# A change to a kernel

A Trainium2 kernel in raw Bass. Each change is traced through the code before it is run; then its result is given, and at the end why.

## The inputs

From the reference program:

~~~python
D_MODEL = 1024
BATCH = 1
SEQ = 256
DEPTH = 2
HEAD_DIM = 64
N_HEADS = D_MODEL // HEAD_DIM
N_KV_GROUPS = 2
HEADS_PER_GROUP = N_HEADS // N_KV_GROUPS
KV_DIM = N_KV_GROUPS * HEAD_DIM
CMP_BLOCK = 32
CMP_STRIDE = 16
CMP_HIDDEN = 256
SEL_BLOCK = 64
N_SELECT = 16
WINDOW = 512
Q_BLOCK = 128
SEL_FORCE = 100.0
ROPE_THETA = 10000.0
SCALE = HEAD_DIM ** -0.5
LRU_WIDTH = D_MODEL
LRU_HEADS = 16
LRU_BLOCK = LRU_WIDTH // LRU_HEADS
LRU_C = 8.0
CONV_WIDTH = 4
SSM_INNER = D_MODEL
SSM_HEAD_DIM = 64
SSM_HEADS = SSM_INNER // SSM_HEAD_DIM
SSM_GROUPS = 2
SSM_STATE = 128
SSM_CHUNK = 128
SSM_CONV_DIM = SSM_INNER + 2 * SSM_GROUPS * SSM_STATE
PEER_HEADS = 8
PEER_KEYS = 128
PEER_EXPERTS = PEER_KEYS * PEER_KEYS
PEER_QUERY_DIM = 256
PEER_HALF = PEER_QUERY_DIM // 2
PEER_TOPK = 16
PEER_CHUNK = 128
N_BRANCH = 3
IN_COLS = sum(IN_SIZES)
EPS = 1e-6
NEG = -1e30
kernel_name = 'hybrid_nsa_rglru_ssd_peer'
~~~

The reference program's inputs, by name, type and shape:

~~~text
x: float32 [1, 256, 1024]
positions: int32 [1, 256]
mix_norm_g: float32 [2, 1024]
w_in: float32 [2, 1024, 9536]
q_norm_g: float32 [2, 64]
k_norm_g: float32 [2, 64]
cmp_pe_k: float32 [2, 32, 64]
cmp_pe_v: float32 [2, 32, 64]
cmp_k_w1: float32 [2, 2048, 256]
cmp_k_w2: float32 [2, 256, 64]
cmp_v_w1: float32 [2, 2048, 256]
cmp_v_w2: float32 [2, 256, 64]
lru_conv_w: float32 [2, 4, 1024]
lru_conv_b: float32 [2, 1024]
lru_w_r: float32 [2, 16, 64, 64]
lru_b_r: float32 [2, 1024]
lru_w_i: float32 [2, 16, 64, 64]
lru_b_i: float32 [2, 1024]
lru_lambda: float32 [2, 1024]
ssm_conv_w: float32 [2, 4, 1536]
ssm_conv_b: float32 [2, 1536]
ssm_dt_bias: float32 [2, 16]
ssm_a_log: float32 [2, 16]
ssm_d: float32 [2, 16]
ssm_norm_g: float32 [2, 1024]
w_branch: float32 [2, 3, 1024, 1024]
w_out: float32 [2, 1024, 1024]
ffn_norm_g: float32 [2, 1024]
peer_w_q: float32 [2, 1024, 2048]
peer_sub_keys: float32 [2, 8, 2, 128, 128]
peer_u: float32 [2, 16384, 1024]
peer_v: float32 [2, 16384, 1024]
~~~

## The kernel

This version passes the check below. Parts that the changes do not touch are left out, as marked.

~~~python
from contextlib import ExitStack
import numpy as np
import concourse.bass as bass
from concourse import mybir
ALU = mybir.AluOpType
ACT = mybir.ActivationFunctionType
F32 = mybir.dt.float32
I32 = mybir.dt.int32
U32 = mybir.dt.uint32
F32R = mybir.dt.float32r
BF16 = mybir.dt.bfloat16
AX = mybir.AxisListType.X
P = 128
D = 1024
S = 256
L = 2
NT = S // P
KT = D // P
DH = 64
G = 2
NP = 8
NCMP = 15
CROWS = 31
CHAT = (slice(0, 31), slice(32, 63))
# ... lines 25 to 31 left out
SH = 16
PH = 8
TOPK = 16
NKEY = 128
# ... lines 36 to 57 left out
VEC = _at
LRU_W = 2 * KT * P
W2 = 2 * 2 * DH
SMALL = VEC + LRU_W + W2
ROW_DTB, ROW_ALOG, ROW_D, ROW_QG, ROW_KG, ROWS = 0, 16, 32, 48, 112, 176
C_ID, C_UP, C_STRICT, C_CAUSAL, C_CMPB, C_CMPM, C_INV, C_IOTA, C_HEAD, CONSTS = (
# ... lines 64 to 73 left out
TAIL = 3
EARLY = 62
GB = 4
EXPERT_SMALL = 4 * (2 * XR * D + 2 * 512 + 2 * 2 * GB * P + 5 * S)
PER_LAYER = {
# ... lines 79 to 89 left out
    "gates_taken_act": 64, "gates_taken_dve": 64, "hT_high": 4, "hT_taken": 4, "h_normed": 4, "h_root": 2,
    "h_turned": 4, "k_root": 2, "k_squares": 2, "k_turned_by_position": 2, "key_scores": 8, "key_scores_taken": 8,
    "kvT_taken": 2, "kv_turned": 2, "lru_conv": 2, "lru_exp": 2, "lru_gate_multiplied": 8, "lru_gate_taken": 4,
    "lru_gated": 1, "lru_gelu": 1, "lru_half_done": 2, "lru_log_a": 2, "lru_one_minus_a2": 2, "lru_root": 2,
    "lru_split": 1, "merge_sigmoid": 3, "merged_split": 4, "norm_gain_loaded": 16, "norm_root": 2, "one_hots": 64,
# ... lines 95 to 106 stand in the diff
    k, j = np.arange(P)[:, None], np.arange(P)[None, :]
    c[:, C_ID:C_ID + P] = k == j
    c[:, C_UP:C_UP + P] = k <= j
    c[:, C_STRICT:C_STRICT + P] = k > j
# ... lines 111 to 117 left out
    c[:, C_IOTA:C_IOTA + NKEY] = np.arange(NKEY)
# ... lines 119 to 122 left out
        self.eng, self.sem, self.n = eng, sem, 0
# ... lines 124 to 128 left out
    def link(self, ins):
        self.add(ins)
        self.settle()
# ... lines 132 to 135 left out
def trunk(nc, x_in, pos_tok, pos_row, const, wstream, small, rows, mix_row, ffn_row, subkeys, xstream, out):
    V, A, PE, PO = nc.vector, nc.scalar, nc.tensor, nc.gpsimd
    with ExitStack() as ctx:
        def sb(name, shape, dt=F32, where=ctx):
            return where.enter_context(nc.sbuf_tensor(name, shape, dt))
        def sem(name):
            return ctx.enter_context(nc.semaphore(name))
        bank = [ctx.enter_context(nc.psum_tensor(f"bank{i}", [P, 512], F32)) for i in range(8)]
        cst = sb("cst", [P, CONSTS])
        ident = cst[:, C_ID:C_ID + P]
        upper = cst[:, C_UP:C_UP + P]
        strict = cst[:, C_STRICT:C_STRICT + P]
        x = sb("x", [P, NT, D])
# ... lines 149 to 165 stand in the diff
        s_dve, s_act, s_pool = sem("dve_chain"), sem("act_chain"), sem("pool_chain")
        s_hi, s_lo = sem("weight_hi"), sem("weight_lo")
        s_proj, s_evac = sem("unit_multiplied"), sem("unit_taken")
# ... lines 169 to 172 left out
        s_ssq, s_nrm, s_nt, s_ntev = sem("norm_root"), sem("x_normed"), sem("x_turned"), sem("xT_taken")
        s_kr, s_krt = sem("k_squares"), sem("k_root")
        s_qr, s_qrt = sem("q_squares"), sem("q_root")
        s_sp, s_spe = sem("softplus_in"), sem("softplus_exp")
# ... lines 177 to 190 left out
        s_sc, s_sctk, s_max, s_exp = sem("scores"), sem("scores_taken"), sem("row_max"), sem("row_exp")
# ... lines 192 to 195 left out
        s_ea, s_adt, s_sd, s_sde = sem("exp_a"), sem("adt"), sem("ssd_sums"), sem("ssd_sums_exp")
        s_xt, s_xtev, s_xd = sem("xs_turned"), sem("xs_taken"), sem("x_times_dt")
        s_cb, s_cbm, s_au = sem("cb"), sem("cb_masked"), sem("adt_upper")
        s_seg, s_dec, s_m = sem("segsum"), sem("decay"), sem("cb_times_decay")
        s_yd, s_ydtk = sem("ssd_y"), sem("ssd_y_taken")
        s_s0, s_s0ev, s_yo, s_yotk = sem("state"), sem("state_taken"), sem("y_off"), sem("y_off_taken")
        s_zy, s_zrt, s_zn, s_zt, s_ztev = (sem("gated_y"), sem("gated_root"), sem("gated_normed"),
                                           sem("gated_turned"), sem("gatedT_taken"))
        s_zsilu = sem("z_silu")
        s_mgs, s_mrg, s_xout = sem("merge_sigmoid"), sem("merged"), sem("x_mixed")
        s_hrow = sem("ffn_row_loaded")
        s_hrt, s_hn, s_ht, s_htev = sem("h_root"), sem("h_normed"), sem("h_turned"), sem("hT_taken")
# ... lines 208 to 212 left out
        s_xu, s_uev, s_gated = sem("expert_unit_multiplied"), sem("expert_gelu"), sem("expert_gated")
# ... lines 214 to 217 left out
        s_phi, s_plo, s_xffn = sem("probs_hi"), sem("probs_lo"), sem("x_ffn")
        s_store = sem("stored")
        dch, ach = Chain(V, s_dve), Chain(A, s_act)
        programs = []
        def layer_programs(layer):
# ... lines 223 to 226 left out
            def past(s):
                return layer * PER_LAYER[s.name]
# ... lines 229 to 236 left out
            def load(sp, u):
                if u >= RING + FIRST:
                    sp.wait_ge(s_proj, past(s_proj) + u - RING + 1)
                elif layer:
                    sp.wait_ge(s_xu, past(s_xu))
# ... lines 242 to 260 left out
            def split_hi(act, u):
                if u >= PIECES:
                    return
                arrived(act, u)
                if nth(u) >= HIS + FIRST:
                    act.wait_ge(s_proj, past(s_proj) + piece(nth(u) - HIS) + 1)
                w, hi, _ = parts(u)
                A.activation(hi, w, ACT.Copy).then_inc(s_hi, 1)
# ... lines 269 to 282 left out
            def token_half(pe, u, t, src, o, cols=256, merging=False):
                w = is_split(pe, u)
                for k in range(KT):
                    if merging and k % 2 == 0:
                        pe.wait_ge(s_op, past(s_op) + k // 2 + 1)
                    mm = three_passes(o, [a[:, k, t * P:(t + 1) * P] for a in src], [a[:, k, 0:cols] for a in w],
                                      k == 0, k == KT - 1)
                return mm
# ... lines 291 to 308 left out
            with mix:
# ... lines 310 to 317 left out
                smw = sb("smw", [P, SMALL], F32, mix)
# ... lines 319 to 341 left out
                normed = big[:, 0:NT * D].rearrange("p (t d) -> p t d", t=NT)
                scr_a, scr_b = big[:, 2048:3072], big[:, 3072:4096]
                scr_act = big[:, 4096:5120]
                gain = big[:, 3072:4096]
# ... lines 346 to 356 left out
                with mid:
# ... lines 358 to 403 left out
                    BU, OU = 2 * BR0, 2 * OUT0
# ... lines 405 to 424 left out
                    SUMS, XS, BTOK, TAKEN = 38, 39, 43, 48
# ... lines 426 to 429 left out
                    def gains(sp):
                        sp.dma_start(gain, mix_row[layer].partition_broadcast(P)).then_inc(s_gain, 16)
# ... lines 432 to 449 stand in the diff
                            sp.dma_start(pr[:], pos_row.partition_broadcast(P)).then_inc(s_in, 16)
# ... lines 451 to 454 left out
                    def mixer_tensor(pe):
                        def turned(t):
                            for h in range(2):
                                pe.wait_ge(s_nrm, past(s_nrm) + 2 * t + h + 1)
                                for j in range(4):
# ... lines 460 to 468 stand in the diff
                                pe.wait_ge(s_ntev, past(s_ntev) + 1)
# ... lines 470 to 479 left out
                        token_half(pe, 1, 0, feat, bank[1][:, 0:256])
                        pe.wait_ge(s_ntev, past(s_ntev) + 4)
                        for u in range(FIRST):
                            token_half(pe, u, 1, feat, bank[u][:, 256:512]).then_inc(s_proj, 1)
# ... lines 484 to 486 left out
                        def unit(u):
                            room(place(u))
                            if u == 2 * KV1 + 1:
                                feature_half(pe, u, 0, feat, bank_of(place(u))[:, 0:S]).then_inc(s_proj, 1)
# ... lines 491 to 494 left out
                        def half_unit(u, f):
                            if f == 0:
                                room(place(u))
                            mm = feature_half(pe, u, f, feat, bank_of(place(u))[:, f * S:(f + 1) * S])
                            if f:
                                mm.then_inc(s_proj, 1)
# ... lines 501 to 528 left out
                        def hidden(half):
                            w1 = []
                            for j, u in enumerate(W1_HALVES[half]):
                                pe.wait_ge(s_blk, past(s_blk) + 2 * half + j + 1)
                                arrived(pe, u)
                                w1.append(ring[:, u % RING].rearrange("p (l c) -> p l c", l=8))
                            for r in range(8):
                                for j in range(2):
                                    mm = PE.matmul(bank[7][CHAT[j], 0:S],
                                                   shifted[:, j, half, r, half:half + CROWS], w1[j][:, r, :],
                                                   start=(half == 0 and r == 0), stop=(half == 1 and r == 7))
                                    if r == 7:
                                        mm.then_inc(s_proj, 1)
# ... lines 542 to 561 left out
                        for g in range(G):
                            for k in range(2):
                                mm = PE.matmul(bank[6][0:8 * NCMP, (2 + g) * DH:(3 + g) * DH],
                                               chV[:, k, g].rearrange("p r c -> p (r c)"), w2[:, 1, k, :],
                                               start=(k == 0), stop=(k == 1))
                        mm.then_inc(s_co, 1)
# ... lines 568 to 570 left out
                        PE.transpose(bank[7][:, 0:NCMP], ck[:], ident[0:NCMP, 0:NCMP]).then_inc(s_ckt, 1)
# ... lines 572 to 574 left out
                        def cmp_scores(t):
# ... lines 576 to 583 left out
                            mm.then_inc(s_cs, 1)
# ... lines 585 to 662 left out
                        for n in range(1, len(units) + 1):
# ... lines 664 to 670 left out
                            elif n == SUMS_AT:
                                room(SUMS)
                                for c in range(NT):
                                    PE.matmul(bank_of(SUMS)[:, 2 * c * SH:(2 * c + 1) * SH], upper, adt[:, c, :], start=True, stop=True)
                                    mm = PE.matmul(bank_of(SUMS)[:, (2 * c + 1) * SH:(2 * c + 2) * SH], strict, adt[:, c, :],
                                                   start=True, stop=True)
                                mm.then_inc(s_sd, 1)
# ... lines 678 to 687 left out
                            if n == NP:
# ... lines 689 to 693 left out
                                feature_half(pe, u, 1, feat, bank_of(place(u))[:, S:2 * S]).then_inc(s_proj, 1)
# ... lines 695 to 702 left out
                        for c in range(NT):
                            for g in range(G):
                                mm = PE.matmul(bank[7][:, (2 * c + g) * P:(2 * c + g + 1) * P],
                                               xbcC[:, 8 + g, c * P:(c + 1) * P], xbcC[:, 10 + g, c * P:(c + 1) * P],
                                               start=True, stop=True)
                        mm.then_inc(s_cb, 1)
# ... lines 709 to 714 left out
                        def segsum(n):
# ... lines 716 to 720 left out
                        def ssd_y(n):
# ... lines 722 to 728 left out
                            for j in range(4):
                                h = 4 * q + j
                                mm = PE.matmul(bank[4 + g][:, (h % 8) * DH:(h % 8 + 1) * DH], dec[:, n % 2, j, :],
                                               xdt[:, c, h * DH:(h + 1) * DH], start=True, stop=True)
                            mm.then_inc(s_yd, 1)
# ... lines 734 to 742 left out
                        for n in range(9):
# ... lines 744 to 752 left out
                            if n:
                                ssd_y(n - 1)
                        pe.wait_ge(s_evac, past(s_evac) + TAKEN)
                        for g in range(G):
                            PE.matmul(bank[g][:], xbcC[:, 10 + g, P:S], s0[:, g, :], start=True, stop=True).then_inc(s_yo, 1)
# ... lines 758 to 769 left out
                        for n in range(8, 12):
# ... lines 771 to 777 stand in the diff
                                act.wait_ge(s_xffn, past(s_xffn) - 2 * NT + 2 * t + 2)
                            else:
                                act.wait_ge(s_xin[t], 16)
                            ach.link(A.activation(scr_act[:], x[:, t, :], ACT.Square, accum_out=st[:, t:t + 1]))
                            A.activation(st[:, 2 + t:3 + t], st[:, t:t + 1], ACT.Sqrt, bias=eps[:], scale=1 / D).then_inc(s_ssq, 1)
# ... lines 783 to 785 left out
                            elif layer == 0:
                                split_hi(act, 1)
                            for h in range(2):
                                act.wait_ge(s_nt, past(s_nt) + 2 * t + h + 1)
                                A.activation(featH[:, 4 * h:4 * h + 4, t * P:(t + 1) * P],
                                             bank[4 + 2 * t + h][:].rearrange("p (f s) -> p f s", f=4), ACT.Copy).then_inc(s_fh, 1)
                            if layer == 0 and t == 0:
                                act.wait_ge(s_firstb, 16)
# ... lines 794 to 800 stand in the diff
                            A.activation(dst, bank_of(place(u))[:].rearrange("p (f s) -> p f s", f=2),
                                         ACT.Copy).then_inc(s_evac, 1)
                        def next_hi(u):
                            split_hi(act, piece(nth(u) + HIS))
# ... lines 805 to 819 left out
                        act.wait_ge(s_proj, past(s_proj) + 2 * KV1 + 2)
# ... lines 821 to 826 left out
                        for n in range(4):
                            take(2 * Q0 + n, tok_q[:, :, 256 * n:256 * (n + 1)])
                            next_hi(2 * Q0 + n)
                            if n == 0:
                                for t in range(NT):
                                    act.wait_ge(s_kr, past(s_kr) + t + 1)
                                    A.activation(st[:, 8 + 6 * t:14 + 6 * t], st[:, 8 + 6 * t:14 + 6 * t], ACT.Sqrt,
                                                 scale=1 / DH).then_inc(s_krt, 1)
# ... lines 835 to 840 left out
                        for n in range(2):
                            take(LX + n, lxT[:, 2 * n:2 * n + 2, PAD:])
                            if n == 0:
                                next_hi(LX + n)
                                for t in range(NT):
                                    act.wait_ge(s_qr, past(s_qr) + t + 1)
                                    A.activation(st[:, 20 + 16 * t:36 + 16 * t], st[:, 20 + 16 * t:36 + 16 * t], ACT.Sqrt,
                                                 scale=1 / DH).then_inc(s_qrt, 1)
# ... lines 849 to 867 left out
                        act.wait_ge(s_proj, past(s_proj) + UNSPLIT[3] + 1)
# ... lines 869 to 882 left out
                        A.activation(kst[:, 0:2], kst[:, 0:2], ACT.Sqrt, scale=1 / DH).then_inc(s_ckrt, 1)
# ... lines 884 to 887 left out
                        def exps(n):
# ... lines 889 to 891 left out
                            for j in range(4):
                                e = A.activation(sc[:, n % 2, j, 0:nk], sc[:, n % 2, j, 0:nk], ACT.Exp,
                                                 bias=rst[:, n % 2, 0, j:j + 1], accum_out=rst[:, n % 2, 1, j:j + 1])
# ... lines 895 to 915 left out
                        def lru_exp(half):
                            act.wait_ge(s_la, past(s_la) + half + 1)
# ... lines 918 to 1005 left out
                        for n in range(4):
                            t, h = n // 2, n % 2
                            act.wait_ge(s_zy, past(s_zy) + n + 1)
                            ach.link(A.activation(zsq[:], tok_z[:, t, h * 512:(h + 1) * 512], ACT.Square,
                                                  accum_out=st[:, 8 + n:9 + n]))
                            A.activation(st[:, 12 + n:13 + n], st[:, 8 + n:9 + n], ACT.Sqrt, bias=eps[:],
                                         scale=2 / D).then_inc(s_zrt, 1)
# ... lines 1013 to 1035 left out
                    if layer == 0:
# ... lines 1037 to 1041 left out
                        pt, ptf = rope_sb("pt", [NT], I32), rope_sb("ptf", [NT])
                        pr, prf = rope_sb("pr", [S], I32), rope_sb("prf", [S])
# ... lines 1044 to 1051 stand in the diff
                            dch.link(V.tensor_tensor(ang[:], over(ptf[:], HALF),
                                                     times(cst[:, C_INV:C_INV + HALF], NT), ALU.mult))
# ... lines 1054 to 1061 left out
                            dch.link(V.scalar_tensor_tensor(arg, turn_n[:], -PI_B, arg, ALU.mult, ALU.add))
                            dch.link(V.scalar_tensor_tensor(arg, turn_n[:], -PI_C, arg, ALU.mult, ALU.add))
# ... lines 1064 to 1083 stand in the diff
                                at = (slice(None), slice(4 * h, 4 * h + 4), slice(t * P, (t + 1) * P))
                                dve.wait_ge(s_fh, past(s_fh) + 2 * t + h + 1)
                                V.tensor_tensor(featL[at], bank[4 + 2 * t + h][:].rearrange("p (f s) -> p f s", f=4),
# ... lines 1087 to 1093 stand in the diff
                        else:
                            dve.wait_ge(s_fhi, 1)
# ... lines 1096 to 1106 left out
                        split_lo(dve, FIRST)
                        V.memset(lxT[:, :, 0:PAD], 0.0).then_inc(s_pads, 1)
# ... lines 1109 to 1116 stand in the diff
                        def head_squares(src, nh, at, squares):
                            a = scr_a[:, 0:nh * DH].rearrange("p (h d) -> p h d", h=nh)
                            v = src.rearrange("p (h d) -> p h d", h=nh)
                            ss = st[:, at:at + nh]
# ... lines 1121 to 1124 left out
                            dve.sem_inc(squares, 1)
                        def head_norm_rope(src, nh, at, gain, root, done, t, between=None):
# ... lines 1127 to 1129 left out
                            ss = st[:, at:at + nh]
                            dve.wait_ge(root, past(root) + t + 1)
                            dch.link(V.reciprocal(ss, ss))
                            dch.link(V.tensor_tensor(v, v, over(ss, DH), ALU.mult))
                            dch.link(V.tensor_tensor(v, v, times(gain, nh), ALU.mult))
# ... lines 1135 to 1424 left out
                        def normed_z(n):
# ... lines 1426 to 1429 left out
                            V.tensor_scalar(z, z, st[:, 16 + n:17 + n], None, ALU.mult).then_inc(s_zn, 1)
# ... lines 1431 to 1502 left out
            def x_load(sp, m):
                if m >= XR:
                    sp.wait_ge(s_xu, past(s_xu) + m - XR + 1)
                else:
                    sp.wait_ge(s_proj, past(s_proj) + PIECES - 4 + m // 2 + 1)
                sp.dma_start(xr[:, m % XR], xstream[layer * (2 * NKEY) + m]).then_inc(s_xl[m % XR], 16)
            def x_hi(act, m):
                if m >= 2 * NKEY:
                    return
                act.wait_ge(s_xl[m % XR], past(s_xl[m % XR]) + 16 * (m // XR + 1))
                if m >= XR:
                    act.wait_ge(s_xu, past(s_xu) + m - XR + 1)
                A.activation(xr_hi[:, m % XR], xr[:, m % XR], ACT.Copy).then_inc(s_xhi, 1)
            def x_lo(eng, m):
                eng.wait_ge(s_xhi, past(s_xhi) + m + 1)
                (PO if m < NKEY else V).tensor_tensor(
                    xr_lo[:, m % XR], xr[:, m % XR], xr_hi[:, m % XR].bitcast(F32), ALU.subtract
                ).then_inc(s_xlo_pool if m < NKEY else s_xlo_dve, 1)
            ffn = ExitStack()
            with ffn:
                h_tok = sb("h_tok", [P, NT, D], F32, ffn)
                subk = sb("subk", [P, 16, P], F32, ffn)
                QU = 2 * PQ0
                EV1 = 48
                with ExitStack() as tmp:
# ... lines 1528 to 1533 stand in the diff
                            load(sp, u)
# ... lines 1535 to 1538 left out
                        for m in range(XR):
                            x_load(sp, m)
# ... lines 1541 to 1561 stand in the diff
                                         bank[(QU + n) % 4][:].rearrange("p (f s) -> p f s", f=2), ACT.Copy).then_inc(s_evac, 1)
                            split_hi(act, QU + n + HIS)
# ... lines 1564 to 1570 left out
                                         bank[6 + n % 2][:].rearrange("p (f s) -> p f s", f=4), ACT.Copy).then_inc(s_psev, 1)
                    def ffn_gpsimd(pool):
# ... lines 1573 to 1581 stand in the diff
                        dve.wait_ge(s_outh, past(s_outh) + 3)
                        add_out(0, 1)
                        def normed_h(t):
                            dve.wait_ge(s_hrt, past(s_hrt) + t + 1)
                            dch.link(V.reciprocal(st[:, 4 + t:5 + t], st[:, 2 + t:3 + t]))
                            for h in range(2):
                                c = slice(512 * h, 512 * (h + 1))
                                V.scalar_tensor_tensor(h_tok[:, t, c], x[:, t, c], st[:, 4 + t:5 + t], g_row[:, c],
                                                       ALU.mult, ALU.mult).then_inc(s_hn, 1)
                        def feat_lo(t):
                            for h in range(2):
                                at = (slice(None), slice(4 * h, 4 * h + 4), slice(t * P, (t + 1) * P))
                                dve.wait_ge(s_fhh, past(s_fhh) + 2 * t + h + 1)
                                V.tensor_tensor(featL[at], bank[4 + 2 * t + h][:].rearrange("p (f s) -> p f s", f=4),
                                                featH[at].bitcast(F32), ALU.subtract).then_inc(s_htev, 1)
                        dve.wait_ge(s_hrow, past(s_hrow) + 16)
                        normed_h(0)
# ... lines 1599 to 1607 stand in the diff
                            split_lo(dve, QU + n)
                        for n in range(8):
                            split_lo(dve, QU + n + HIS)
                    def ffn_tensor(pe):
                        def turned_h(t):
                            for h in range(2):
                                pe.wait_ge(s_hn, past(s_hn) + 2 * t + h + 1)
                                for j in range(4):
                                    tr = PE.transpose(bank[4 + 2 * t + h][:, j * P:(j + 1) * P],
# ... lines 1617 to 1623 stand in the diff
                        for n in range(1, 4):
                            out_half(n, 0).then_inc(s_outh, 1)
                        for n in range(1, 4):
# ... lines 1627 to 1633 stand in the diff
                                pe.wait_ge(s_evac, past(s_evac) + EV1 + n - 3)
                            feature_unit(pe, QU + n, feat, bank[(QU + n) % 4])
                        pe.wait_ge(s_subk, past(s_subk) + 16)
                        pe.wait_ge(s_evac, past(s_evac) + EV1 + 8)
                        for n in range(8):
# ... lines 1639 to 1641 left out
                            for j in range(4):
                                hx = 4 * (n % 4) + j
                                mm = PE.matmul(bank[6 + n % 2][:, j * P:(j + 1) * P], qpT[:, hx, t * P:(t + 1) * P],
                                               subk[:, hx, :], start=True, stop=True)
                            mm.then_inc(s_ps, 1)
            wide.close()
            with ExitStack() as tmp:
                sb("expert_pieces", [P, 2 * XR * D], F32, tmp)
                pair_at = nc.sbuf_base
                sb("third_hot", [P, 2, 2, S], F32, tmp)
                p_hi = alias("p_hi", [P, 2, 2, S], F32R, offset=pair_at)
# ... lines 1653 to 1675 left out
                GBANKS = 3
# ... lines 1677 to 1717 left out
                def expert_tensor(pe):
                    def u_unit(m):
# ... lines 1720 to 1729 left out
                        for k in range(KT):
                            mm = three_passes(b, [a[:, k, :] for a in w], [a[:, k, :] for a in feat],
                                              k == 0, k == KT - 1)
                        mm.then_inc(s_xu, 1)
# ... lines 1734 to 1741 left out
                    for g in range(GT):
# ... lines 1743 to 1750 left out
                        for j in range(GB):
                            for third in range(1, 4):
                                mm = PE.matmul(bank[g % GBANKS][:, j * P:(j + 1) * P], hots(g)[:, j, 0, :], hots(g)[:, j, third, :],
                                               start=third == 1, stop=third == 3)
                        mm.then_inc(s_gates, 1)
                        if g < MIXED:
                            u_unit(EARLY + g)
                    for m in range(EARLY + MIXED, NKEY):
# ... lines 1759 to 1772 stand in the diff
                    for i in range(NKEY - TAIL):
                        value(i, 0)
                        value(i, 1).then_inc(s_xu, 1)
                    for i in range(NKEY - TAIL, NKEY):
# ... lines 1777 to 1783 stand in the diff
                    def activations(m):
                        act.wait_ge(s_xu, past(s_xu) + m + 1)
                        A.activation(acts[:, m - 1:m + 1, :], pair(m), ACT.Gelu_apprx_tanh).then_inc(s_uev, 1)
                    def late_activations(q):
                        m = EARLY + 2 * q + 1
                        n = GB * spread_before(q)
                        act.wait_ge(s_xu, past(s_xu) + m + 1)
# ... lines 1791 to 1794 left out
                    def weighted(g):
                        act.wait_ge(s_hot, past(s_hot) + g + 1)
                        s = GB * g + BY_ACT
                        for third in range(1, 4):
                            made = A.activation(hots(g)[:, BY_ACT, third, :], hots(g)[:, BY_ACT, 3, :], ACT.Copy,
                                                scale=choice[:, third + 1, s:s + 1])
# ... lines 1801 to 1826 left out
                    def p_hi_pair(r):
                        if r < NKEY // 2:
                            if r >= 2:
                                act.wait_ge(s_xu, past(s_xu) + VU + 2 * (r - 2) + 2)
# ... lines 1831 to 1861 left out
                def expert_vector(dve):
# ... lines 1863 to 1969 left out
                    def p_lo_pair(r):
                        if r < NKEY // 2:
# ... lines 1972 to 1982 left out
                    for i in range(NKEY):
                        if i and i % 2 == 0:
                            p_lo_pair(i // 2 + 1)
                        if i + XR - 1 < NKEY:
                            x_lo(dve, VU + i + XR - 1)
# ... lines 1988 to 1998 stand in the diff
                "sync": (mixer_sync, ffn_sync, expert_sync), "tensor": (mixer_tensor, ffn_tensor, expert_tensor),
                "scalar": (mixer_scalar, ffn_scalar, expert_scalar), "gpsimd": (mixer_gpsimd, ffn_gpsimd, expert_gpsimd),
                "vector": (mixer_vector, ffn_vector, expert_vector), "gains": gains, "vectors": vectors, "more_vectors": more_vectors,
                "load_first": load_first, "load_first_rest": load_first_rest, "split_hi": split_hi, "split_lo": split_lo, "add_sums": add_sums,
            })
        for layer in range(L):
            layer_programs(layer)
        with nc.Block(no_gpsimd_drain=True) as block:
            @block.sync
            def _(sp):
                for p in programs:
# ... lines 2010 to 2018 stand in the diff
                    for stage in p["tensor"]:
                        stage(pe)
            @block.scalar
            def _(act):
# ... lines 2023 to 2026 left out
            def _(pool):
# ... lines 2028 to 2031 left out
            def _(dve):
# ... lines 2033 to 2042 left out
def _layout(a):
# ... lines 2044 to 2051 left out
    small = np.zeros((L, P, SMALL), np.float32)
# ... lines 2053 to 2120 left out
~~~

## The check

Each version is built for the chip and then run in the instruction-level simulator with its race detector on. The run must end, and the outputs must be finite and agree with the reference within bounds. A version can fail by a data race, a semaphore race, a deadlock, NaN or inf, wrong values, a read of memory that it has not written, or a refusal by the build. The simulator fills memory that was never written with NaN and refuses most reads of bytes that still belong to an earlier tile. The race detector takes semaphore waits and drains, with what follows from them, as order. Queue order serves between TensorE's matmuls and transposes, except in the row-tile case below; on another engine it does not order a compute instruction's write after an earlier compute instruction's read, whatever the distance. It also counts as data races, when nothing orders them, two engines on one PSUM bank and 32-partition quadrant, reads included; two matmuls from different row tiles of one tiling mode into one bank and quadrant; and two Pool instructions in which different Q7 cores both read or both write the same 16 partitions, the cores being counted from each operand's start partition. A wait on an engine's compute instruction covers its earlier compute instructions. Most reads of SBUF or PSUM bytes last written under another tensor's name are refused, padding included.

## Change 1, to the kernel above

~~~diff
--- before.py
+++ after.py
@@ -95,12 +95,12 @@
     "one_hots_weighted_act": 64, "one_hots_weighted_dve": 64, "one_hots_weighted_pool": 64, "out_first_tokens": 3, "pads_zero": 2,
     "probsT_taken_act": 16, "probsT_taken_dve": 8, "probs_hi": 64, "probs_lo": 64, "probs_scaled": 16,
     "probs_turned": 16, "qT_taken": 4, "q_root": 2, "q_squares": 2, "q_turned": 4, "q_turned_by_position": 2,
-    "row_exp": 16, "row_max": 16, "rows_loaded": 16, "scores": 16, "scores_taken": 32, "segsum": 8, "small_loaded": 16,
-    "small_rest_loaded": 16, "softplus_exp": 1, "softplus_in": 1, "ssd_sums": 1, "ssd_y": 8, "ssd_y_taken": 4,
+    "row_exp": 16, "row_max": 16, "rows_loaded": 16, "scores": 16, "scores_taken": 32, "segsum": 8, "small_loaded": 32,
+    "softplus_exp": 1, "softplus_in": 1, "ssd_sums": 1, "ssd_y": 8, "ssd_y_taken": 4,
     "ssm_conv": 1, "ssm_silu": 1, "state": 2, "state_taken": 2, "subkeys_loaded": 16, "unit_multiplied": 66,
-    "unit_taken": 56, "values_first_tokens": 1, "weight_hi": 62, "weight_lo": 62, "weights_loaded_0": 256,
+    "unit_taken": 56, "values_first_tokens": 2, "weight_hi": 62, "weight_lo": 62, "weights_loaded_0": 256,
     "weights_loaded_1": 256, "weights_loaded_2": 256, "weights_loaded_3": 256, "xT_high": 4, "xT_taken": 4, "x_ffn": 4,
-    "x_mixed": 4, "x_normed": 4, "x_times_dt": 2, "x_turned": 4, "xs_turned": 5, "y_off": 2, "z_silu": 1,
+    "x_mixed": 5, "x_normed": 4, "x_times_dt": 2, "x_turned": 4, "xs_turned": 5, "y_off": 2, "z_silu": 1,
 }
 def constants():
     c = np.zeros((P, CONSTS), np.float32)
@@ -149,17 +149,19 @@
         featH, featL = sb("featH", [P, KT, S], F32R), sb("featL", [P, KT, S], F32R)
         rope_c = sb("rope_c", [P, NT, DH])
         rope_s = sb("rope_s", [P, NT, DH])
+        reset_at = nc.sbuf_base
         reset_log = sb("reset_log", [P, S])
         eps = sb("eps", [P, 1])
         st = sb("st", [P, 64])
+        zeros = nc.alloc_sbuf_tensor_at("zeros", [P, 2 * S], BF16, offset=reset_at)
         layer_at = nc.sbuf_base
         s_in = sem("inputs_loaded")
-        s_setup, s_cst, s_xin = sem("setup"), sem("constants_loaded"), [sem(f"x_loaded_{t}") for t in range(NT)]
+        s_setup, s_cst, s_xin = sem("setup"), sem("identity_loaded"), [sem(f"x_loaded_{t}") for t in range(NT)]
         s_gain, s_fh, s_fhh = sem("norm_gain_loaded"), sem("xT_high"), sem("hT_high")
         s_first = [sem(f"first_weights_loaded_{u}") for u in range(FIRST)]
         s_outh, s_vsum = sem("out_first_tokens"), sem("values_first_tokens")
         loaded = [sem(f"weights_loaded_{i}") for i in range(RING)]
-        s_small, s_small2 = sem("small_loaded"), sem("small_rest_loaded")
+        s_small, s_spread = sem("small_loaded"), sem("gain_row_spread")
         s_firstb, s_fhi, s_flo = sem("first_weights_rest_loaded"), sem("first_half_high"), sem("first_half_low")
         s_rows = sem("rows_loaded")
         s_subk = sem("subkeys_loaded")
@@ -432,18 +434,19 @@
                     def vectors(sp):
                         sp.dma_start(smw[:, 0:SMALL // 2], small[layer, :, 0:SMALL // 2]).then_inc(s_small, 16)
                     def more_vectors(sp):
-                        sp.dma_start(smw[:, SMALL // 2:], small[layer, :, SMALL // 2:]).then_inc(s_small2, 16)
+                        sp.dma_start(smw[:, SMALL // 2:], small[layer, :, SMALL // 2:]).then_inc(s_small, 16)
                         sp.dma_start(row[:], rows[layer].partition_broadcast(P)).then_inc(s_rows, 16)
                     def mixer_sync(sp):
                         if layer == 0:
                             sp.dma_start(x[:, 0, :], x_in[0:P, :]).then_inc(s_xin[0], 16)
-                            gains(sp)
-                            sp.dma_start(cst[:], const).then_inc(s_cst, 16)
+                            sp.dma_start(cst[:, 0:C_STRICT], const[:, 0:C_STRICT]).then_inc(s_cst, 16)
+                            sp.dma_start(gain[0:1, :], mix_row[0:1, :]).then_inc(s_gain, 16)
                             load_first(sp, 0)
                             sp.dma_start(x[:, 1, :], x_in[P:S, :]).then_inc(s_xin[1], 16)
                             load_first_rest(sp)
                             load_first(sp, 1)
                             load(sp, FIRST)
+                            sp.dma_start(cst[:, C_STRICT:], const[:, C_STRICT:]).then_inc(s_in, 16)
                             vectors(sp)
                             more_vectors(sp)
                             sp.dma_start(pt[:], pos_tok).then_inc(s_in, 16)
@@ -460,9 +463,22 @@
                                     tr = PE.transpose(bank[4 + 2 * t + h][:, j * P:(j + 1) * P],
                                                       normed[:, t, (4 * h + j) * P:(4 * h + j + 1) * P], ident)
                                 tr.then_inc(s_nt, 1)
+                        def unread(n):
+                            for _ in range(n):
+                                PE.matmul(bank[7][:], zeros[:, 0:P], zeros[:], start=True, stop=True)
                         if layer == 0:
+                            pe.wait_ge(s_setup, 1)
+                            unread(8)
                             pe.wait_ge(s_cst, 16)
+                            pe.wait_ge(s_gain, 16)
+                            for h in range(2):
+                                mm = PE.matmul(bank[2 + h][:], cst[0:1, C_UP:C_UP + P], gain[0:1, 512 * h:512 * (h + 1)],
+                                               start=True, stop=True)
+                            mm.then_inc(s_spread, 1)
+                            unread(6)
                         turned(0)
+                        if layer == 0:
+                            unread(4)
                         first_w = [a.rearrange("p (k c) -> p k c", k=KT) for a in parts(0)[1:]]
                         for k in range(KT):
                             if k == 0:
@@ -771,7 +787,7 @@
                             branch(n, yc)
                     def mixer_scalar(act):
                         if layer == 0:
-                            act.wait_ge(s_setup, 1)
+                            act.wait_ge(s_setup, 2)
                             A.activation(st[:, 62:63], eps[:], ACT.Sqrt)
                         for t in range(NT):
                             if layer:
@@ -794,7 +810,7 @@
                                 A.activation(first_hi[0][:, HALF_W:], first[0][:, HALF_W:], ACT.Copy).then_inc(s_hi, 1)
                         split_hi(act, FIRST)
                         if layer == 0:
-                            act.wait_ge(s_setup, 2)
+                            act.wait_ge(s_setup, 3)
                             A.activation(trig, arg, ACT.Sin).then_inc(s_setup, 1)
                         def take(u, dst):
                             act.wait_ge(s_proj, past(s_proj) + u + 1)
@@ -1044,8 +1060,7 @@
                         ang, turn_n = rope_sb("ang", [NT, HALF]), rope_sb("turn_n", [2, NT, HALF])
                         arg, trig = rope_sb("arg", [2, NT, HALF])[:], rope_sb("trig", [2, NT, HALF])[:]
                         def turns(dve):
-                            dve.wait_ge(s_in, 32)
-                            dve.wait_ge(s_cst, 16)
+                            dve.wait_ge(s_in, 48)
                             dch.add(V.tensor_copy(ptf[:], pt[:]))
                             dch.link(V.tensor_copy(prf[:], pr[:]))
                             dch.add(V.tensor_scalar(reset_log[:], prf[:], 0.0, RESET_LOG, ALU.is_equal, ALU.mult))
@@ -1064,20 +1079,22 @@
                             dch.link(V.tensor_scalar(arg[:, 1], arg[:, 1], np.pi / 2, None, ALU.add))
                             V.tensor_scalar(arg, arg, SIN_MAX, -SIN_MAX, ALU.min, ALU.max).then_inc(s_setup, 1)
                             split_lo(dve, FIRST + 1)
-                            dve.wait_ge(s_setup, 3)
+                            dve.wait_ge(s_setup, 4)
                             dch.add(V.tensor_copy(rope_c[:, :, 0:HALF], trig[:, 1]))
                             dch.add(V.tensor_copy(rope_c[:, :, HALF:DH], trig[:, 1]))
                             dch.add(V.tensor_scalar(rope_s[:, :, 0:HALF], trig[:, 0], -1.0, None, ALU.mult))
                             dch.link(V.tensor_copy(rope_s[:, :, HALF:DH], trig[:, 0]))
                     def mixer_vector(dve):
                         if layer == 0:
+                            V.memset(zeros[:], 0.0).then_inc(s_setup, 1)
                             V.memset(eps[:], EPS).then_inc(s_setup, 1)
                         def norm(t):
                             dve.wait_ge(s_ssq, past(s_ssq) + t + 1)
                             dch.link(V.reciprocal(st[:, 4 + t:5 + t], st[:, 2 + t:3 + t]))
                             for h in range(2):
                                 c = slice(512 * h, 512 * (h + 1))
-                                V.scalar_tensor_tensor(normed[:, t, c], x[:, t, c], st[:, 4 + t:5 + t], gain[:, c],
+                                g = gain[:, c] if layer else bank[2 + h][:]
+                                V.scalar_tensor_tensor(normed[:, t, c], x[:, t, c], st[:, 4 + t:5 + t], g,
                                                        ALU.mult, ALU.mult).then_inc(s_nrm, 1)
                         def feat_lo(t):
                             for h in range(2):
@@ -1087,7 +1104,10 @@
                                                 featH[at].bitcast(F32), ALU.subtract).then_inc(s_ntev, 1)
                         if layer:
                             programs[layer - 1]["add_sums"](dve, 0)
-                        dve.wait_ge(s_gain, past(s_gain) + 16)
+                        if layer:
+                            dve.wait_ge(s_gain, past(s_gain) + 16)
+                        else:
+                            dve.wait_ge(s_spread, 1)
                         norm(0)
                         if layer:
                             programs[layer - 1]["add_sums"](dve, 1)
@@ -1109,8 +1129,7 @@
                         V.memset(xbcT[:, :, 0:PAD], 0.0).then_inc(s_pads, 1)
                         if layer == 0:
                             turns(dve)
-                        dve.wait_ge(s_small, past(s_small) + 16)
-                        dve.wait_ge(s_small2, past(s_small2) + 16)
+                        dve.wait_ge(s_small, past(s_small) + 32)
                         dve.wait_ge(s_rows, past(s_rows) + 16)
                         for u in range(FIRST + 1 + (layer == 0), 6):
                             split_lo(dve, u)
@@ -1528,6 +1547,8 @@
                     qpT = sb("qpT", [P, 16, S], F32, tmp)
                     g_row = sb("g_row", [P, D], F32, tmp)
                     sq = sb("sq", [P, D], F32, tmp)
+                    def out_bank(n, t):
+                        return 0 if (n, t) == (3, 1) else 2 * t + n // 2
                     def ffn_sync(sp):
                         sp.dma_start(subk[:], subkeys[layer]).then_inc(s_subk, 16)
                         for u in range(BU + 12, 2 * PQ0):
@@ -1541,21 +1562,32 @@
                     def ffn_scalar(act):
                         split_hi(act, OU + 3)
                         A.activation(st[:, 62:63], eps[:], ACT.Sqrt)
-                        for t in range(NT):
-                            act.wait_ge(s_xout, past(s_xout) + 2 * t + 1)
-                            ach.link(A.activation(sq[:, 0:512], x[:, t, 0:512], ACT.Square, accum_out=st[:, 56 + t:57 + t]))
-                            ach.link(A.activation(st[:, 58 + t:59 + t], st[:, 56 + t:57 + t], ACT.Identity, bias=eps[:], scale=1 / D))
-                            act.wait_ge(s_xout, past(s_xout) + 2 * t + 2)
-                            ach.link(A.activation(sq[:, 512:], x[:, t, 512:], ACT.Square, accum_out=st[:, t:t + 1]))
-                            A.activation(st[:, 2 + t:3 + t], st[:, t:t + 1], ACT.Sqrt, bias=st[:, 58 + t:59 + t], scale=1 / D
-                                         ).then_inc(s_hrt, 1)
-                            if t == 0:
-                                split_hi(act, QU)
+                        def squares(t, n, cols, before):
+                            act.wait_ge(s_xout, past(s_xout) + n)
+                            ach.link(A.activation(sq[:, cols], x[:, t, cols], ACT.Square, accum_out=st[:, 56 + n:57 + n]))
+                            return dict(bias=before, scale=1 / D)
+                        def mean(t, n, cols, before):
+                            ach.link(A.activation(st[:, 4 + n:5 + n], st[:, 56 + n:57 + n], ACT.Identity,
+                                                  **squares(t, n, cols, before)))
+                            return st[:, 4 + n:5 + n]
+                        def root(t, n, cols, before):
+                            A.activation(st[:, 2 + t:3 + t], st[:, 56 + n:57 + n], ACT.Sqrt,
+                                         **squares(t, n, cols, before)).then_inc(s_hrt, 1)
+                        def hT_high(t):
                             for h in range(2):
                                 act.wait_ge(s_ht, past(s_ht) + 2 * t + h + 1)
                                 A.activation(featH[:, 4 * h:4 * h + 4, t * P:(t + 1) * P],
                                              bank[4 + 2 * t + h][:].rearrange("p (f s) -> p f s", f=4), ACT.Copy).then_inc(s_fhh, 1)
-                            split_hi(act, QU + 1 + t)
+                        half, third_q, last_q = slice(0, 512), slice(512, 768), slice(768, D)
+                        root(0, 2, slice(512, D), mean(0, 1, half, eps[:]))
+                        split_hi(act, QU)
+                        so_far = mean(1, 3, half, eps[:])
+                        split_hi(act, QU + 1)
+                        hT_high(0)
+                        so_far = mean(1, 4, third_q, so_far)
+                        root(1, 5, last_q, so_far)
+                        hT_high(1)
+                        split_hi(act, QU + 2)
                         for n in range(8):
                             act.wait_ge(s_proj, past(s_proj) + QU + n + 1)
                             A.activation(qpT[:, 2 * n:2 * n + 2, :],
@@ -1573,9 +1605,9 @@
                         for m in range(XR - 1):
                             x_lo(pool, m)
                     def ffn_vector(dve):
-                        def add_out(t, h):
-                            xv = x[:, t, h * 512:(h + 1) * 512]
-                            V.tensor_tensor(xv, xv, bank[2 * t + h][:], ALU.add).then_inc(s_xout, 1)
+                        def add_out(t, h, cols=slice(0, 512)):
+                            xv = x[:, t, h * 512 + cols.start:h * 512 + cols.stop]
+                            V.tensor_tensor(xv, xv, bank[out_bank(2 * h + cols.start // 256, t)][:, cols], ALU.add).then_inc(s_xout, 1)
                         dve.wait_ge(s_outh, past(s_outh) + 1)
                         add_out(0, 0)
                         split_lo(dve, OU + 3)
@@ -1599,9 +1631,11 @@
                         dve.wait_ge(s_proj, past(s_proj) + OU + 2)
                         add_out(1, 0)
                         split_lo(dve, QU)
+                        dve.wait_ge(s_proj, past(s_proj) + OU + 3)
+                        add_out(1, 1, slice(0, 256))
                         feat_lo(0)
                         dve.wait_ge(s_proj, past(s_proj) + OU + 4)
-                        add_out(1, 1)
+                        add_out(1, 1, slice(256, 512))
                         normed_h(1)
                         feat_lo(1)
                         for n in range(1, 3):
@@ -1617,7 +1651,7 @@
                                                       h_tok[:, t, (4 * h + j) * P:(4 * h + j + 1) * P], ident)
                                 tr.then_inc(s_ht, 1)
                         def out_half(n, t):
-                            return token_half(pe, OU + n, t, op, bank[2 * t + n // 2][:, n % 2 * 256:(n % 2 + 1) * 256],
+                            return token_half(pe, OU + n, t, op, bank[out_bank(n, t)][:, n % 2 * 256:(n % 2 + 1) * 256],
                                               merging=n == 0 and t == 0)
                         out_half(0, 0)
                         out_half(0, 1).then_inc(s_proj, 1)
@@ -1627,7 +1661,13 @@
                             if n == 3:
                                 turned_h(0)
                             out_half(n, 1).then_inc(s_proj, 1)
+                        def unread(n):
+                            for _ in range(n):
+                                PE.matmul(bank[4][:], featH[:, 0, 0:P], featH[:, 0:4, 0:P], start=True, stop=True)
+                        pe.wait_ge(s_htev, past(s_htev) + 2)
+                        unread(7)
                         turned_h(1)
+                        unread(3)
                         pe.wait_ge(s_htev, past(s_htev) + 3)
                         for n in range(8):
                             if n >= 4:
@@ -1759,14 +1799,14 @@
                         u_unit(m)
                     pe.wait_ge(s_gev_v, past(s_gev_v) + GT)
                     pe.wait_ge(s_gev_a, past(s_gev_a) + GT)
-                    def value(i, t):
+                    def value(i, t, halves=range(2)):
                         pe.wait_ge(s_plo, past(s_plo) + i // 2 + 1)
                         pe.wait_ge(s_xlo_dve, past(s_xlo_dve) + i + 1)
                         m = VU + i
                         ph = p_hi[:, pslot(i // 2), i % 2, t * P:(t + 1) * P]
                         pl = acts_lo[i // QUARTER][:, i % QUARTER, t * P:(t + 1) * P]
                         for p, w, first_one, last in ((ph, xr_hi, True, False), (ph, xr_lo, False, False), (pl, xr_hi, False, True)):
-                            for h in range(2):
+                            for h in halves:
                                 mm = PE.matmul(bank[2 * t + h][:], p, w[:, m % XR, h * 512:(h + 1) * 512],
                                                start=first_one and i == 0, stop=last and i == NKEY - 1)
                         return mm
@@ -1777,7 +1817,10 @@
                         mm = value(i, 0)
                     mm.then_inc(s_vsum, 1)
                     for i in range(NKEY - TAIL, NKEY):
-                        value(i, 1).then_inc(s_xu, 1)
+                        mm = value(i, 1, [0])
+                    mm.then_inc(s_vsum, 1)
+                    for i in range(NKEY - TAIL, NKEY):
+                        value(i, 1, [1]).then_inc(s_xu, 1)
                 def expert_scalar(act):
                     def pair(m):
                         return ubank(m)[:].rearrange("p (i s) -> p i s", i=2)
@@ -1988,11 +2031,11 @@
                         if layer + 1 < L and i in (103, 109):
                             programs[layer + 1]["split_lo"](dve, (i - 103) // 6)
                 def add_sums(dve, t):
-                    if t == 0:
-                        dve.wait_ge(s_vsum, past(s_vsum) + 1)
-                    else:
-                        dve.wait_ge(s_xu, past(s_xu) + 2 * NKEY)
                     for h in range(2):
+                        if t == 0 or h == 0:
+                            dve.wait_ge(s_vsum, past(s_vsum) + t + 1)
+                        else:
+                            dve.wait_ge(s_xu, past(s_xu) + 2 * NKEY)
                         xv = x[:, t, h * 512:(h + 1) * 512]
                         V.tensor_tensor(xv, xv, bank[2 * t + h][:], ALU.add).then_inc(s_xffn, 1)
             programs.append({
@@ -2010,9 +2053,11 @@
                     for stage in p["sync"]:
                         stage(sp)
                 for t in range(NT):
-                    sp.wait_ge(s_xffn, L * PER_LAYER["x_ffn"] - 2 * NT + 2 * (t + 1))
-                    sp.dma_start(out[t * P:(t + 1) * P, :], x[:, t, :]).then_inc(s_store, 16)
-                sp.wait_ge(s_store, 16 * NT)
+                    for h in range(2):
+                        sp.wait_ge(s_xffn, L * PER_LAYER["x_ffn"] - 2 * NT + 2 * t + h + 1)
+                        cols = slice(h * 512, (h + 1) * 512)
+                        sp.dma_start(out[t * P:(t + 1) * P, cols], x[:, t, cols]).then_inc(s_store, 16)
+                sp.wait_ge(s_store, 16 * 2 * NT)
             @block.tensor
             def _(pe):
                 for p in programs:
~~~

### Trace

1. Diff in order.
 - PER_LAYER: small_loaded 32, values_first_tokens 2, x_mixed 5.
 - `zeros` (BF16, 512 columns) placed at the address of `reset_log`; `s_small2` removed, `s_spread` added.
 - `cst` DMA cut in two (s_cst, s_in); the layer-0 gain DMA becomes one row.
 - PE: `unread` matmuls into bank 7, and a K=1 spread of gain into banks 2 and 3.
 - s_setup thresholds move up by one; s_in wait goes to 48; `norm` reads banks 2/3 in layer 0; s_small wait goes to 32.
 - ffn: `out_bank`, act split into `squares/mean/root/hT_high`, split `add_out`, `unread` into bank 4.
 - Experts: tail of t=1 by halves, s_vsum 2; `add_sums` per half; output stored in four DMAs.

2. `zeros`: 2*256 BF16 is 1024 bytes, and `reset_log` [P,256] F32 is 1024 bytes, so the alias fits exactly. DVE writes `zeros` first and increments s_setup to 1; PE waits for 1 before `unread(8)`. Does the later write of `reset_log` in `turns` overtake a PE read of `zeros`? The last read is `unread(4)`, after `turned(0)`. The t=1 transposes come later on PE; act waits on their s_nt before writing featH, and feat_lo for t=1 waits `s_fh` 3 and 4. The printed `split_lo(dve, FIRST)` and pad memsets stand between that part and `turns`; the call of feat_lo(1) itself is left out, but PE needs s_ntev 4 early for its first units. `reset_log` is read only after it is written under its own name. Closed on that reading.

3. s_setup: zeros 1, eps 2, arg 3, Sin 4. Act waits 2 before reading eps, 3 before Sin; DVE waits 4 before trig. The first three increments are DVE's in order and the fourth follows act's wait. No threshold can be met by another increment.

4. Constants: `cst[:, 0:C_STRICT]` carries ident and upper, the only parts used by the spread and transposes. The rest counts on s_in with pos_tok and pos_row, 3*16 = 48, and the only printed wait is for all 48, so no partial count is ambiguous. C_INV is read after it. `strict` at SUMS_AT follows adt, produced by DVE well after `turns`. Waits of Pool on constants are in left-out lines and are not judged.

5. Spread: `cst[0:1, C_UP:C_UP+P]` is row k=0 of k<=j, so 128 ones; K=1, M=128, N=512 in F32 fills one bank per half. PE waits s_cst 16 and s_gain 16, so row 0 is written. bank[2+h][p, c] becomes gain[512h+c], which matches `gain[:, c]`. s_spread is on the second matmul and covers the first. DVE takes one PSUM operand, which is legal.
 Could PE overwrite bank 2 or 3 before norm(1) reads it? First units use bank[u] for u < FIRST, and two `load_first` calls (0 and 1) show FIRST = 2. Later units follow `s_ntev` 4, hence after the t=1 transposes that waited s_nrm 3 and 4. The same chain orders the K=1 row tile against later writes. `unread` writes only bank 7, which transposes of t=1, h=1 overwrite later on the same queue with the full array; nobody reads bank 7 before that.

6. s_gain: layer 0 adds 16 through one DMA, so layer 1's past 16 + 16 holds. The DVE reuse of gain's bytes as scr_b follows s_spread, which covers PE's read.

7. s_small: two DMAs into one count, one printed wait at 32, then 64 for layer 1. Only the total is awaited. A use of `s_small2` in an unseen line cannot be established.

8. ffn banks: out_bank for t=0 gives 0,0,1,1; for t=1 gives 2,2,3,0. Piece (3,1) lands in bank 0, columns 256:512. Was bank 0 already read? `add_out(0, 0)` precedes `normed_h(0)` on DVE, and PE runs `turned_h(0)`, waiting on s_hn, before (3,1). Ordered. `add_out(1,1,slice(0,256))` calls out_bank(2,1)=3, columns 0:256, after proj OU+3; PE may then be writing bank 0, a different bank. The second call reads out_bank(3,1)=0, columns 256:512, after OU+4. The x columns are 512:768 and 768:1024. PE's next writes to banks 0 to 3 follow `turned_h(1)`, hence all adds.

9. s_xout: DVE increments 1 to 5 for (0,0), (0,1), (1,0), (1,1 low), (1,1 high). Act's n = 1..5 reads columns 0:512, 512:1024, 0:512, 512:768, 768:1024 in step. `squares` is called as a keyword argument, so Square is emitted and settled before Identity or Sqrt. Sum: ss1/D + eps, then ss2/D + that under the root; for t=1 three terms. Correct values.

10. Columns of `st`: sums in 57..61, means in 5, 7 and 8. Does st[:,5] collide with `normed_h(1)`, which writes 4+1? Act's read as bias is in root(0,2), before s_hrt 1; DVE writes 5 after s_hrt 2. Ordered. Column 8 served mixer sums; those reads precede s_xout through z's chain, and layer 1 rewrites it after later waits. 62 is the dummy root.

11. Cycles in ffn. Act: root(0), split_hi(QU), mean at xout 3, split_hi(QU+1), hT_high(0), mean at 4, root at 5, hT_high(1). The early calls followed by QU+n+HIS imply HIS = 3, so split_hi(QU+1) needs proj OU+3, piece (2,1), which PE does before `turned_h(0)`. DVE: add (1,0), split_lo(QU), add at OU+3, feat_lo(0), add at OU+4, normed_h(1), feat_lo(1). PE's (3,1) needs only s_hn 2. Then `s_htev` 2 follows feat_lo(0), which needs hT_high(0). No circle.

12. `unread` into bank 4: s_htev 2 implies DVE and act finished reading banks 4 and 5, and featH columns 0:128 are written. Act writes featH columns 128:256 meanwhile, disjoint bytes. F32R operands, [P,128] by 512, fit one bank. Later bank-4 matmuls are on the same queue.

13. Expert tail: t=0 for i=125..127 gives vsum 1; t=1 h=0 ends bank 2 and gives vsum 2; t=1 h=1 gives the last three s_xu, total unchanged. Each x slot is released only by its h=1 use. start is at i=0 and stop at i=127 per bank. add_sums for t=1 reads bank 2 after vsum 2 while PE writes bank 3, then bank 3 after xu 2*NKEY. The past of 2 agrees.

14. Stores: thresholds 8-4+2t+h+1 = 5, 6, 7, 8 match the order t, h; four DMAs give 64 = 16*2*NT.

15. Weighing: no printed step ends in a fault. The riskiest new access is the DVE write of `reset_log` over `zeros`, closed by feat_lo's wait on `s_fh` behind the t=1 transposes; next is (3,1) in bank 0, closed by `turned_h(0)`. What remains are unseen waits on s_cst, s_small or s_xout. The forecast is a pass.

Verdict before the run: it passes the check (chance of passing: 86 in 100).

### Result

The version passed the check. It also gave the right result on a Trainium2 chip.

## Why change 1 passed

A near version failed with a data race:

~~~text
PsumBankConflict: PSUM bank conflict (core 0): DVE READ(bank3) and the earlier PE WRITE(bank3) both use PSUM bank 3, partitions 0-31, and nothing orders them: the earlier instruction is PE instruction #3097 and engine DVE is only synchronized with PE instructions through #3077.
Prior Instruction I-4879 :  PE Matmult out=[dt.float32@bank3_set+256:[[512, 128], [1, 256]]] in=[dt.float32r@ring_hi_0_set+4864:[[6144, 128], [1, 256]], dt.float32r@opL_0_55_set+896:[[2048, 128], [1, 128]]] start_tensor_calc=False stop_tensor_calc=False tile_size=(128, 128) tile_position=(0, 0) 
[cut]
~~~

From that version to this one:

~~~diff
--- before.py
+++ after.py
@@ -1548,4 +1548,6 @@
                     g_row = sb("g_row", [P, D], F32, tmp)
                     sq = sb("sq", [P, D], F32, tmp)
+                    def out_bank(n, t):
+                        return 0 if (n, t) == (3, 1) else 2 * t + n // 2
                     def ffn_sync(sp):
                         sp.dma_start(subk[:], subkeys[layer]).then_inc(s_subk, 16)
@@ -1606,5 +1608,5 @@
                         def add_out(t, h, cols=slice(0, 512)):
                             xv = x[:, t, h * 512 + cols.start:h * 512 + cols.stop]
-                            V.tensor_tensor(xv, xv, bank[2 * t + h][:, cols], ALU.add).then_inc(s_xout, 1)
+                            V.tensor_tensor(xv, xv, bank[out_bank(2 * h + cols.start // 256, t)][:, cols], ALU.add).then_inc(s_xout, 1)
                         dve.wait_ge(s_outh, past(s_outh) + 1)
                         add_out(0, 0)
@@ -1650,5 +1652,5 @@
                                 tr.then_inc(s_ht, 1)
                         def out_half(n, t):
-                            return token_half(pe, OU + n, t, op, bank[2 * t + n // 2][:, n % 2 * 256:(n % 2 + 1) * 256],
+                            return token_half(pe, OU + n, t, op, bank[out_bank(n, t)][:, n % 2 * 256:(n % 2 + 1) * 256],
                                               merging=n == 0 and t == 0)
                         out_half(0, 0)
~~~

The place most easily broken is the early add of the third output quarter. DVE waits for `past(s_proj) + OU + 3` and runs `add_out(1, 1, slice(0, 256))` on bank 3, columns 0:256, while PE may already be in `out_half(3, 1)`. The rule, from the check and the Trainium skill's PSUM page, is that two engines may not touch one bank and quadrant unordered, whatever the columns.

`return 0 if (n, t) == (3, 1) else 2 * t + n // 2` sends that last quarter to bank 0. Bank 0 is free there: `add_out(0, 0)` precedes `normed_h(0)` on DVE, and `turned_h(0)` waits on `s_hn` before `out_half(3, 1)`.

In the near version both quarters sat in bank 3. Its message shows a PE write at `bank3_set+256` with 256 columns. PE #3097 is 20 past #3077: 8 transposes of `turned_h(0)` plus 12 matmuls, three passes for k = 0 to 3. The `opL` offset 896 = 3*256 + 128 agrees with k = 3, t = 1. The DVE read's instruction is cut, but #3077 is then the last matmul of `out_half(2, 1)`, which carries the count OU + 3, and the early add is the only printed DVE read of bank 3 between the waits for OU + 3 and OU + 4. The lines that differ are `out_bank` and its two uses.

The trace in hindsight. The forecast was right. Step 8 decided it: 0,0,1,1 and 2,2,3,0 recount correctly, and it tied bank 0's reuse to `turned_h(0)`. Step 15 ranked that access second, behind `reset_log` over `zeros`. Step 2 rested on a left-out call of `feat_lo(1)`; step 5 inferred FIRST = 2 and step 11 HIS = 3 from call patterns; step 4 left Pool's constant waits open and step 7 a possible leftover `s_small2`. The pass settles for the check that no such unseen line broke this build or run; the separate chip run gave the right result.

To carry over. When an accumulated result is read in smaller pieces so that reading starts earlier, check that the piece the PE is still writing lies in another PSUM bank, and that an existing wait shows the reused bank was already read.
